# A change to a kernel

A Trainium2 kernel in raw Bass. Each change is traced through the code before it is run; then its result is given, and at the end why.

## The inputs

From the reference program:

~~~python
D_MODEL = 1024
BATCH = 1
SEQ = 512
DEPTH = 1
HEAD_DIM = 64
DIFF_HEADS = 4
DIFF_V_DIM = 2 * HEAD_DIM
DSA_HEADS = 4
DSA_LATENT = 128
DSA_V_DIM = 64
IDX_HEADS = 8
IDX_DIM = 32
DSA_TOPK_MAX = 256
MOBA_HEADS = 4
MOBA_BLOCK = 256
MOBA_TOPK_MAX = 3
N_BUCKETS = 32
MAX_DISTANCE = 128
N_BIAS_HEADS = DIFF_HEADS + DSA_HEADS + MOBA_HEADS
D_FF = 4 * D_MODEL
Q_BLOCK = 128
MOBA_Q_CHUNK = 32
EPS = 1e-6
A_Q = DIFF_HEADS * 2 * HEAD_DIM
A_K = DIFF_HEADS * 2 * HEAD_DIM
A_V = DIFF_HEADS * DIFF_V_DIM
B_Q = DSA_HEADS * DSA_LATENT
B_KV = DSA_LATENT
B_IQ = IDX_HEADS * IDX_DIM
B_IK = IDX_DIM
B_IW = IDX_HEADS
C_QKV = MOBA_HEADS * HEAD_DIM
G_COLS = 3 * D_MODEL
SPLIT_SIZES = (A_Q, A_K, A_V, B_Q, B_KV, B_IQ, B_IK, B_IW, C_QKV, C_QKV, C_QKV, G_COLS)
IN_COLS = A_Q + A_K + A_V + B_Q + B_KV + B_IQ + B_IK + B_IW + 3 * C_QKV + G_COLS
DEPTH_2 = 2
DEEPNORM_ALPHA = (2 * DEPTH_2) ** 0.25
DEEPNORM_BETA = (8 * DEPTH_2) ** -0.25
LN_EPS = 1e-5
CONV_CH = D_MODEL
def setup_inputs(seed=0):
    out = dict(first_inputs(seed))
    for name, value in second_inputs(seed + 1).items():
        if name != "x":
            out[name + "_2"] = value
    return out
def setup_inputs(seed=0):
    import zlib
    import numpy as np
    out = dict(_drawn_inputs(seed))
    spreads = {}
    factors = {'norm_mix': 4.771,
     'gate_b': 8.0,
     'diff_subln': 7.499,
     'dsa_kv_norm': 8.0,
     'norm_mlp': 3.163,
     'even_conv_b_2': 8.0,
     'even_conv_ln_g_2': 8.0,
     'even_conv_ln_b_2': 8.0,
     'even_ssm_conv_b_2': 8.0,
     'even_d_skip_2': 8.0,
     'even_ssm_norm_g_2': 8.0,
     'odd_head_norm_g_2': 8.0}
    for name, (base, spread) in spreads.items():
        noise = np.random.default_rng([zlib.crc32(name.encode()), seed]).standard_normal(out[name].shape)
        drawn = base * np.exp(spread * noise) if base else spread * noise
        out[name] = __import__('jax').numpy.asarray(drawn.astype(out[name].dtype))
    for name, factor in factors.items():
        out[name] = (out[name] * factor).astype(out[name].dtype)
    return out
~~~

## The kernel

This version passes the check below. Parts that the changes do not touch are left out, as marked.

~~~python
import math
from contextlib import ExitStack
import numpy as np
import concourse.bass as bass
from concourse import mybir
F32 = mybir.dt.float32
F32R = mybir.dt.float32r
ALU = mybir.AluOpType
ACT = mybir.ActivationFunctionType
AX = mybir.AxisListType
P = 128
D = 1024
# ... lines 13 to 24 left out
FC = FF // P
LAM_INIT = 0.8 - 0.6 * math.exp(0.0)
COL_AQ, COL_AK, COL_AV, COL_BQ = 0, 512, 1024, 1536
COL_BKV = 2048
COL_IQ = COL_BKV + 128
COL_IK = COL_IQ + 256
COL_IW = COL_IK + 32
COL_CQ = COL_IW + 8
COL_CK = COL_CQ + 256
COL_CV = COL_CK + 256
COL_G = COL_CV + 256
ALPHA = 4 ** 0.25
CONV_W = 31
SSM_CONV = 4
SSM_HEADS = 16
XBC = D + 2 * 2 * 128
XBC_C = XBC // P
EV_VAL, EV_GATE, EV_Z, EV_XBC, EV_DT = 0, D, 2 * D, 3 * D, 3 * D + XBC
GLA_HEADS = 4
GLA_C = 64
OD_Q, OD_K, OD_V, OD_G, OD_LOW = 0, 512, 1024, 2048, 3072
GLA_RANK = 16
MEM = 256
WC = 128
# ... lines 49 to 55 stand in the diff
TAIL = LEAD = 3
Q_PLACES = {1: (2, 5, 8, 10), 2: (1, 3, 5, 8, 10)}
OUT_ORDER = [(t + j, half) for t in (0, 2) for half in range(2) for j in range(2)]
O_LEAD = 8192
MOD_ROWS = (2, 3)
ADA_PLACES = tuple(4864 + 1024 * j for j in range(7)) + tuple(14848 + 1024 * j for j in range(6))
ADA_LATE = 40
STEPS = range(16)
XBC_ORDER = (0, 1, 2, 3, 8, 10, 4, 5, 6, 7, 9, 11)
XBC_FIRST = 10
def t5_bucket(n):
    n = np.maximum(n, 0)
    nf = np.maximum(n, 1).astype(np.float32)
    half = BUCKETS // 2
    large = half + (np.log(nf / np.float32(half)) / np.float32(math.log(128 / half)) * np.float32(half)).astype(np.int32)
    return np.where(n < half, n, np.minimum(large, BUCKETS - 1))
def shape_constants():
    i = np.arange(P)
    ident = np.eye(P, dtype=np.float32)
    upper = (i[:, None] <= i[None, :]).astype(np.float32)
    seg_mask = np.where(i[:, None] <= i[None, :], 0.0, NEG).astype(np.float32)
    again = np.tile((np.arange(S) % GLA_C != 0).astype(np.float32), (P, 1))
    causal = np.zeros((P, S), np.float32)
    causal[:, S - P:] = np.where(i[:, None] >= i[None, :], 0.0, NEG)
# ... lines 80 to 90 left out
        self.sem, self.name, self.known = sem, name, known
        self.count, self.marks = 0, {}
    def up(self, *mark, by=1):
        self.count += by
        if mark:
            self.marks[mark] = self.count
        return by
# ... lines 98 to 102 left out
    def wait_ge(self, progress, *mark):
        value = mark[0] if isinstance(mark[0], int) else progress.at(*mark)
        if value > self.seen.get(progress.name, 0):
            self.seen[progress.name] = value
            self.e.wait_ge(progress.sem, value)
class Ring:
    def __init__(self, name, bufs, rings, after=None):
        self.bufs, self.after, self.known = bufs, after, rings.known and rings.known[name]
        self.place, self.freed, self.n = {}, {}, 0
        self.holds, self.out, self.before = [None] * len(bufs), set(), {}
# ... lines 113 to 131 left out
        self.before[key] = progress.name, count
# ... lines 133 to 158 left out
class Unit:
    def __init__(self, name, m, dram, x="X", tokens=S, split=True, first=True, final=True, pair=False, out=None,
# ... lines 161 to 164 left out
        self.kc, self.cols = dram[0].shape[0] // P, sum(d.shape[1] for d in dram)
        self.n = self.raw = self.raw_before = self.high = self.high_before = self.room = None
        self.low = "dve"
# ... lines 168 to 170 left out
def columns_of(name, w, c0, cols, x, tokens=S, lead=False):
    return [Unit(name, m, [w[:, c0 + m * P:c0 + (m + 1) * P]], x, tokens, pair=lead and m == 0) for m in range(cols // P)]
def in_parts(name, parts, groups):
    return [Unit(name, m, [w[:, m * P:(m + 1) * P]], x, first=p == 0, final=p == len(parts) - 1, out=(name, m),
                 apart=group == groups[-1])
            for group in groups for p, (w, x) in enumerate(parts) for m in group]
def plan(A):
# ... lines 178 to 215 left out
    for j, name in enumerate(("b second", "b fill", "b third")):
# ... lines 217 to 229 left out
    def mlp(stage, w1, w2, x):
        plans[stage, "ff1"] = after_norm((stage, "ff1"), columns_of(("ff1", stage), w1, 0, FF, x))
        if stage == 0:
            for j, u in enumerate(ada[ADA_LATE:]):
# ... lines 234 to 246 left out
    plans["ev xbc"], plans["ev xbc end"] = units[:XBC_FIRST], units[XBC_FIRST:]
# ... lines 248 to 259 left out
    for n, u in enumerate(yout):
# ... lines 261 to 291 left out
    plans["gla low"] = [Unit("low", 0, [odd[:, OD_LOW:OD_LOW + GLA_RANK]], "X7")]
# ... lines 293 to 307 left out
    for name, us in plans.items():
        if name[-1] == "lead":
            first = every.index(us[0])
            for j, u in enumerate(us):
                u.high, u.room = HIGH_SLOTS + j, every[first - TAIL - 1]
            us[-1].raw = RAW_SLOTS
    for j, u in enumerate(plans["mod"][:len(ADA_PLACES)]):
        u.raw = RAW_SLOTS + 1 + j
    raw_users, high_users, raws, highs = {}, {}, 0, 0
    for n, u in enumerate(every):
# ... lines 318 to 320 left out
        if u.split and u.high is None:
            u.high, highs = highs % HIGH_SLOTS, highs + 1
        u.raw_before, raw_users[u.raw] = raw_users.get(u.raw), u
        if u.split:
            u.high_before, high_users[u.high] = high_users.get(u.high), u
    by_name = {(u.name, u.m): u for u in every}
    for u in every[by_name["cv", 0].n:by_name["gate", KC].n] + every[by_name["evv", 1].n:by_name["yout", KC - 1].n + 1]:
        u.low = "pool"
    plans["y lead"][1].low = plans["y lead"][2].low = "dve"
    plans["project parts"] = [project[:2]] + [[u] for u in project[2:]]
    return plans, every, by_name
def program(nc, A, out, schedule):
    ctx = ExitStack()
    with ctx:
# ... lines 335 to 342 left out
        low_by = {"dve": dve, "pool": pool}
# ... lines 344 to 373 left out
        lamb = sb("lamb", [P, 3 * P])
        modc = sb("modc", [P, 7 * KC])
        soft = sb("soft", [P, 64])
        gates = sb("gates", [P, 2, S])
        gbh = sb("gbh", [P, 24])
        ident = const[:, 0:P]
        upper = const[:, P:2 * P]
        seg_mask = const[:, 2 * P:3 * P]
        again = const[:, 3 * P:3 * P + S]
        causal = const[:, 3 * P + S:3 * P + 2 * S]
        flip = const[:, 3 * P + 2 * S:4 * P + 2 * S]
        banks = [ctx.enter_context(nc.psum_tensor(f"ps{i}", [P, 512], F32)) for i in range(8)]
        def area(off, *shape, r=False):
            n = int(np.prod(shape))
            assert off + n <= ARENA, (off, shape)
            v = (arena_r if r else arena)[:, off:off + n]
            if len(shape) == 2:
                v = v.rearrange("p (a b) -> p a b", a=shape[0])
            if len(shape) == 3:
                v = v.rearrange("p (a b c) -> p a b c", a=shape[0], b=shape[1])
            return v, off + n
        def chunks(a, kc, cols):
            return a[:, 0:kc * cols].rearrange("p (k c) -> p k c", k=kc)
        def flat(u, r):
# ... lines 398 to 403 stand in the diff
        att_out = Ring("att_out", banks[7:8], rings)
        att4 = Ring("att4", banks[4:8], rings)
        sq_rings = {}
        before = None
        EVEN_SQ = ("conv", "g0", "g1")
        for st in ("mix", "n0", "r0", "r1", "conv", "g0", "g1") + tuple((i, j) for i in (1, 2) for j in range(3)):
            if st not in EVEN_SQ[1:]:
                before = Ring(f"sq {st}", [sq[:, 0, :], sq[:, 1, :]], rings, after=before)
            sq_rings[st] = before
        gate_ring = Ring("gates", [gates[:, j, :] for j in range(2)], rings)
        ada_late_ring = Ring("ada late", [gates[:, j, 0:2 * P].rearrange("p (a b) -> p a b", a=2) for j in range(2)], rings)
        st_ring = Ring("soft", [soft[:, 4 * j:4 * j + 4] for j in range(8)], rings)
        xin, o1 = area(0, NT, D)
        packs, _ = area(o1, 6, P)
        pack_lists = [
            [("norm_mix", 8), ("gate_b", 24), ("norm_mlp", 8), ("norm_final", 8), ("diff_subln", 1),
             ("dsa_kv_norm", 1), ("ada_b", 48), ("c", 8)],
            [("even_conv_b_2", 8), ("even_conv_ln_g_2", 8), ("even_conv_ln_b_2", 8),
             ("even_ssm_conv_b_2", 12), ("even_ssm_norm_g_2", 8), ("even_ssm_conv_w_2", 48),
             ("odd_b_gate_2", 4), ("odd_head_norm_g_2", 2)],
            [("ln_g_2", 48), ("ln_b_2", 48)],
        ]
        col = {}
        for n, names in enumerate(pack_lists):
# ... lines 428 to 566 left out
        low, o = area(o, S)
# ... lines 568 to 586 left out
        def half_place(u, half):
            if u.apart:
                return lin if half == 0 or u.m == KC - 1 else att4, (*u.out, half), slice(0, HALF)
# ... lines 590 to 620 left out
        tap_slots |= {("xbc", m): 1 for m in XBC_ORDER[8:XBC_FIRST]} | {("xbc end",): 6}
        tap_slots |= {("scan", st): 3 if st < 14 else 2 if st == 14 else 0 for st in STEPS}
        out_items = plans["y lead"] + plans["y out"]
        tap_slots |= {("y out", i): 0 if isinstance(u, Step) else (4 if i < 12 else 3) if u.name != "yout" else 2 if i < 3 else 5
                      for i, u in enumerate(out_items)}
# ... lines 626 to 647 left out
        def sync_program(e):
# ... lines 649 to 656 left out
            for u in units:
# ... lines 658 to 668 left out
                for d in u.dram:
                    dst = chunks(raw_slots[u.raw][0], u.kc, u.cols)[:, :, c:c + d.shape[1]]
# ... lines 671 to 679 left out
        def tensor_program(e):
# ... lines 681 to 692 left out
                                            start=True, stop=True)
                        elif u.name == "dt":
                            last = e.transpose(b[:, j * 16:(j + 1) * 16], g[0:16, j * P:(j + 1) * P], ident[0:16, 0:16])
                        else:
                            last = e.transpose(b[:, j * P:(j + 1) * P], g[:, j * P:(j + 1) * P], ident)
                    last.then_inc(pe.sem, pe.up("turn", u.name, u.m))
                    gate_ring.free(pe, "turn", u.name, u.m)
            def bank_of(u):
                if not u.first:
                    return lin.of(*u.out)
                b, freed = lin.take(*u.out)
                w.wait_ge(*freed)
                return b
            def half_bank(u, half):
                ring, key, cols = half_place(u, half)
                if not u.first or half and not u.apart:
                    return ring.of(*key)[:, cols]
                b, freed = ring.take(*key)
                w.wait_ge(*freed)
                return b[:, cols]
            def tail_products(u, half):
                b, hs = half_bank(u, half), HALVES[half]
                hi, lo = chunks(high_flat(u), u.kc, u.cols), chunks(flat(u, 1), u.kc, u.cols)
                if half and not u.apart:
# ... lines 717 to 728 stand in the diff
                hs = HALVES[half]
                outs = [(lin.of(*u.out) if half else bank_of(u))[:, hs] for u in us]
                for k in range(KC):
# ... lines 732 to 741 stand in the diff
                lows = [(k, u, b) for k in range(KC) for u, b in zip(us, outs)]
                if us[0].room is None:
                    lows.sort(key=lambda v: v[1].n)
                for k, u, b in lows:
                    hi = chunks(high_flat(u), u.kc, u.cols)
                    _, xl = chunk_of(u, k)
                    w.wait_ge(dve, "xl", u.x, k, half)
                    last = e.matmul(b, hi[:, k, :], xl[:, hs], start=False, stop=k == KC - 1)
                    if half and k == KC - 1:
                        last.then_inc(pe.sem, pe.up("unit", u.n))
            def half_sums(st, half):
                hs = HALVES[half]
                if st in BLOCK_NORMS:
                    b, freed = att4.take("m", st, half)
                    w.wait_ge(*freed)
                    w.wait_ge(pool, "sums", st, KC - 2, half)
                    e.matmul(b[:, 0:HALF], ones[:, :], acc_s[:, hs], start=True, stop=False)
                    w.wait_ge(dve, "h", st, KC - 1, half)
                    e.matmul(b[:, 0:HALF], ones[:, :], hT[:, KC - 1, hs], start=False, stop=True).then_inc(
                        pe.sem, pe.up("m", st, half))
                b, freed = att4.take("q", st, half)
                w.wait_ge(*freed)
                w.wait_ge(dve, "sumq", st, KC - 2, half)
                e.matmul(b[:, 0:HALF], ones[:, :], acc_q[:, hs], start=True, stop=False)
                w.wait_ge(act, "sq", st, KC - 1, half)
                e.matmul(b[:, 0:HALF], ones[:, :], sq_rings[st].of(st, KC - 1, half)[:, hs], start=False, stop=True).then_inc(
                    pe.sem, pe.up("q", st, half))
                sq_rings[st].free(pe, st, KC - 1, half)
            def half_norm(st, tail, lead=None):
                for u in tail:
                    tail_products(u, 0)
                tail_products(tail[0], 1)
                half_sums(st, 0)
                for u in tail[1:]:
                    tail_products(u, 1)
                if lead:
                    lead_products(lead, 0, lambda: half_sums(st, 1), 2)
                    lead_products(lead, 1)
                else:
                    half_sums(st, 1)
            def products(us, part=None, ks=None):
                if ks is None:
                    ks = range(us[0].kc) if part is None else range(part * KC // 2, (part + 1) * KC // 2)
                outs = [(lin.of(*u.out) if ks[0] else bank_of(u))[0:u.cols, 0:u.tokens] for u in us]
                for k in ks:
# ... lines 787 to 798 stand in the diff
            def ada_total(m):
                b, freed = att_now[0].take("ada", m)
                w.wait_ge(*freed)
                w.wait_ge(dve, "ada sum", m)
                two_parts(b[:, 0:1], m)
            def two_parts(b, m):
                a = ada_place(m).of(m)
                e.matmul(b, a[:, 0, :], ones[:, 0:1], start=True, stop=False)
                e.matmul(b, a[:, 1, :], ones[:, 0:1], start=False, stop=True).then_inc(pe.sem, pe.up("ada", m))
                ada_place(m).free(pe, m)
            def mod_rows(b, i):
                k = MOD_ROWS[i]
                for h in range(2):
                    u = mods[2 * k + h]
                    w.wait_ge(d_raw[u.raw], "unit", u.n)
                    w.wait_ge(dve, "cond")
                    for j in range(KC):
                        at = i * 16 + h * KC + j
                        last = e.matmul(b[:, at:at + 1], flat(u, 0)[:, j * P:(j + 1) * P], cond[:, k, :], start=True, stop=True)
                last.then_inc(pe.sem, pe.up("mod rows", i))
            def memory_turn(li, k):
                b, freed = att_now[0].take("mem", li, k)
                w.wait_ge(*freed)
                w.wait_ge(d_mem[li], "mem")
# ... lines 823 to 914 left out
            for i, part in enumerate(plans["project parts"]):
# ... lines 916 to 945 left out
            for i in range(17):
                if i < 16:
                    h, qt = tiles[i]
                    for m in range(2):
                        rows = slice(DH * m, DH * (m + 1))
# ... lines 951 to 1004 left out
            def row_scores(name, h, qt):
                if name == "c":
                    rows = slice(DH * (h % 2), DH * (h % 2 + 1))
# ... lines 1008 to 1014 left out
            def moba_fill(i):
                for u in plans["moba", i]:
                    products([u], ks=range(0 if u.name == "branch" else KC // 2, u.kc))
# ... lines 1018 to 1021 left out
            def dsa_fill(j):
                for u in dsa_units[j]:
                    products([u], ks=range(0 if u.name == "branch" else KC // 2 if j == 2 else AHEAD, u.kc))
# ... lines 1025 to 1104 left out
            def scan_inputs(c, g):
                cs = slice(c * P, (c + 1) * P)
# ... lines 1107 to 1112 left out
            def scan_groups(c, g):
                cs = slice(c * P, (c + 1) * P)
# ... lines 1115 to 1143 left out
            run_units(plans["ev xbc end"][:1])
            scan_decay(1)
            run_units(plans["ev xbc end"][1:])
# ... lines 1147 to 1151 left out
                    scan_groups(0, 1)
                scan_output(st)
                if st == 0:
                    products(plans["scan", 1], 0)
                if q4 == 0:
                    scan_inputs(c, 1)
                    if c:
                        scan_groups(c, 1)
                elif c < NT - 1 and q4 == 1:
                    scan_state(c, 0)
                elif c < NT - 1 and q4 == 2:
                    scan_inputs(c + 1, 0)
                    scan_groups(c + 1, 0)
                elif c < NT - 1:
                    scan_state(c, 1)
                if st == STEPS[-1]:
                    products(plans["scan", st], ks=(4, 5))
                    group_sums(0)
                    products(plans["scan", st], ks=(6, 7))
                elif st:
                    products(plans["scan", st | 1], st % 2)
            lead = plans["y lead"]
            def group_products(k, low):
                for u in lead[:2]:
# ... lines 1176 to 1189 stand in the diff
            for k in range(2):
                group_products(k, True)
            group_sums(1)
            for k in range(2, 4):
                group_products(k, True)
            products(lead[2:], 0)
            run("gated")
            products(lead[:2], 1)
            products(lead[2:], 1)
            run("y out")
            run_units(plans["conv wait"][:1])
            m_sum, freed = att4.take("m", "conv")
            w.wait_ge(*freed)
            q_sum, freed = att4.take("q", "conv")
            w.wait_ge(*freed)
            w.wait_ge(pool, "sums", "conv", KC - 2)
            e.matmul(m_sum[:, :], ones[:, :], acc_s, start=True, stop=False)
            w.wait_ge(pool, "sumq", "conv", KC - 2)
            e.matmul(q_sum[:, :], ones[:, :], conv_q, start=True, stop=False)
            w.wait_ge(act, "conv out", KC - 1)
            e.matmul(m_sum[:, :], ones[:, :], conv[:, KC - 1, :], start=False, stop=True).then_inc(pe.sem, pe.up("m", "conv"))
            w.wait_ge(act, "sq", "conv", KC - 1)
            e.matmul(q_sum[:, :], ones[:, :], sq_rings["conv"].of("conv", KC - 1), start=False, stop=True).then_inc(
                pe.sem, pe.up("q", "conv"))
# ... lines 1214 to 1276 left out
            run("gla low")
            run("gla first")
            for hd in range(4):
# ... lines 1280 to 1282 left out
                w.wait_ge(act, "low", 0)
                e.matmul(b[:, :], wg2[0:GLA_RANK, hd * P:(hd + 1) * P], low[0:GLA_RANK, :], start=True, stop=True).then_inc(
# ... lines 1285 to 1297 left out
            for t in range(NT):
                ts_ = slice(t * P, (t + 1) * P)
# ... lines 1300 to 1317 left out
            for t in range(NT):
# ... lines 1319 to 1323 left out
                for half in range(2):
                    n = 2 * t + half
                    hs = slice(half * GLA_C, (half + 1) * GLA_C)
# ... lines 1327 to 1360 left out
            run((2, "q"))
            cross_attention(2)
            half_norm((2, 2), plans[(2, "ff2"), "tail"])
            for t, half in OUT_ORDER:
                b, freed = att4.take("out", t, half)
                w.wait_ge(*freed)
                w.wait_ge(act, "hb", (2, 2), half * 4 + 3, 2 * t // NT)
                for j in range(4):
                    last = e.transpose(b[:, j * P:(j + 1) * P], hT[:, half * 4 + j, t * P:(t + 1) * P], ident)
                last.then_inc(pe.sem, pe.up("out", t, half))
        def scalar_program(e):
            w = Once(e)
            turned = []
            rounded = [0]
            att_now = [att]
            def copy(o, i, *mark, scale=1.0):
                return e.activation(o, i, ACT.Copy, scale=scale).then_inc(act.sem, act.up(*mark))
            def round_ahead(n):
                while rounded[0] <= split_to[n]:
                    u = units[rounded[0]]
                    rounded[0] += 1
                    if u.split:
                        w.wait_ge(d_raw[u.raw], "unit", u.n)
                        if u.room:
# ... lines 1385 to 1391 stand in the diff
                    b = att_now[0].of("turn", u.name, u.m)
                    src = b[:, 0:u.tokens].rearrange("p (t c) -> p t c", c=P)
                    cols = slice(u.m * P, (u.m + 1) * P)
                    w.wait_ge(pe, "turn", u.name, u.m)
                    if u.name == "iw":
                        copy(iw, b[:, 0:32].rearrange("p (a b) -> p a b", a=NT), "iw",
                             scale=IDX_HEADS ** -0.5 * IDX_DIM ** -0.5)
                    elif u.name == "dt":
                        copy(dt_, b[:, 0:64], "dt raw")
                    elif u.name == "cv":
                        w.wait_ge(pool, "cv zero")
                        for par in range(2):
                            h = slice(par * DH, (par + 1) * DH)
                            e.activation(cv[:, :, 2 * u.m + par, h], src[:, :, h], ACT.Copy).then_inc(
                                act.sem, act.up("stored", u.name, u.m))
                    else:
                        dst = {"av": av, "ov": gv}.get(u.name, vv)
                        e.activation(dst[:, :, cols], src, ACT.Copy).then_inc(act.sem, act.up("stored", u.name, u.m))
                    att_now[0].free(act, "turn", u.name, u.m)
            def high_part(o, i, source, k, *marks):
                for progress, *mark in marks:
                    w.wait_ge(progress, *mark)
                e.activation(o, i, ACT.Copy).then_inc(act.sem, act.up("xh", source, k))
            def square(st, i, src, progress, *mark):
# ... lines 1416 to 1436 left out
            def moments(st, half):
                hs = HALVES[half]
                if st in BLOCK_NORMS:
                    b = att4.of("m", st, half)[:, 0:HALF]
                    w.wait_ge(pe, "m", st, half)
                    e.activation(mean[:, hs], b, ACT.Copy, scale=1.0 / D).then_inc(act.sem, act.up("mean", st, half))
# ... lines 1443 to 1459 left out
            def half_norm(st, tail, lead, high):
# ... lines 1461 to 1468 left out
                for k in range(2):
                    high(k, 0)
                square_half(tail[1], 1)
                for k in range(2, 4):
                    high(k, 0)
                square_half(tail[2], 1)
                at = 7 if lead else 5
                for k in range(4, at):
                    high(k, 0)
                moments(st, 1)
                if lead:
                    high(KC - 1, 0)
                root(st, 1)
                for k in range(at + (1 if lead else 0), KC):
                    high(k, 0)
                if lead:
                    round_ahead(lead[0].n)
                for k in range(KC):
                    high(k, 1)
# ... lines 1488 to 1497 left out
            def evacuate(u):
# ... lines 1499 to 1501 left out
                b = lin.of(*u.out)[0:u.cols, 0:u.tokens]
# ... lines 1503 to 1506 left out
                elif name in TURNED:
# ... lines 1508 to 1510 left out
                    copy(g[0:u.cols, 0:u.tokens], b, "turned", name, m)
# ... lines 1512 to 1514 left out
                elif name in ("kv", "ik", "low"):
                    w.wait_ge(pe, "unit", u.n)
                    copy({"kv": kvT, "ik": ik}.get(name, low[0:GLA_RANK, :]), b, name, m)
# ... lines 1518 to 1574 left out
            def ffn_part(st, m):
                w.wait_ge(pool if m % 2 else dve, "ffn", st, m)
                e.activation(ffn_high(m), ffn_h[:, m, :], ACT.Copy).then_inc(act.sem, act.up("xh", ("f", st, m // KC), m % KC))
            def memory_part(li, k):
                b = att_now[0].of("mem", li, k)
                w.wait_ge(pe, "mem", li, k)
                e.activation(mem_high[:, k:k + 2, :], b[:, :].rearrange("p (a b) -> p a b", a=2), ACT.Copy).then_inc(
                    act.sem, act.up("xh", ("mem", li), k))
                act.marks["xh", ("mem", li), k + 1] = act.count
            def run_steps(steps):
                steps = list(steps)
                while steps:
                    u = steps.pop(0)
                    if isinstance(u, Step):
                        if u.name != "ada end":
# ... lines 1590 to 1633 left out
            for i, part in enumerate(plans["project parts"]):
# ... lines 1635 to 1727 left out
            def merged_high(k):
                w.wait_ge(pool, "merged", KC + k)
                w.wait_ge(pe, *unit_mark("gate", 2 * KC - 1))
                e.activation(XH[:, k, :], merged[:, k, :], ACT.Copy, scale=0.5).then_inc(act.sem, act.up("xh", "X1", k))
# ... lines 1732 to 1743 left out
            def mlp(st, bias=None):
                run(((st, "ff1"), "lead"))
                for n, u in enumerate(plans[st, "ff1"]):
# ... lines 1747 to 1760 left out
            def final_high(k, half):
                hs = HALVES[half]
                w.wait_ge(dve, "h", "r1n", k, half)
                e.activation(XH[:, k, hs], hT[:, k, hs], ACT.Copy).then_inc(act.sem, high_done("X3", k, half))
# ... lines 1765 to 1797 left out
            nexts = dict(zip(plans["ev gv"] + plans["ev xbc"], plans["ev gv"][1:] + plans["ev xbc"] + plans["ev xbc end"]))
            for i, u in enumerate(plans["ev gv"]):
# ... lines 1800 to 1856 left out
            run_steps(plans["ev xbc end"][:1])
            scan_decay(1)
            conv_out("xbc end")
            run_steps(plans["ev xbc end"][1:])
# ... lines 1861 to 1911 left out
            def conv_high(k):
                w.wait_ge(dve, "u", k)
                w.wait_ge(pe, *unit_mark("z", KC - 1))
                e.activation(XH[:, k, :], conv[:, k, :], ACT.Copy, scale=0.5).then_inc(act.sem, act.up("xh", "X4", k))
# ... lines 1916 to 1926 left out
            def layer_high(st):
                def high(k, half):
# ... lines 1929 to 1932 left out
                return high
# ... lines 1934 to 1996 left out
            run("gla low")
# ... lines 1998 to 2016 left out
            for i in range(2):
# ... lines 2018 to 2022 left out
                w.wait_ge(dve, "to end", i)
                e.activation(to_end[:, i, :, :], to_end[:, i, :, :], ACT.Exp, scale=1.0 / 16.0).then_inc(
                    act.sem, act.up("to end", i))
# ... lines 2026 to 2062 left out
            def head_high(half):
                hs = HALVES[half]
                for k in range(KC):
                    w.wait_ge(dve, "gated", k, half)
                    w.wait_ge(pe, *unit_mark("og", KC - 1))
                    e.activation(XH[:, k, hs], gT[:, k, hs], ACT.Copy).then_inc(act.sem, high_done("X8", k, half))
# ... lines 2069 to 2091 left out
                if k:
                    mixer_high(k - 1)
                run((2, "norm", k))
            mixer_high(KC - 1)
            for n in range(3):
                layer_biases((2, 0))(n)
            run((2, "kv"))
            flush()
            run((2, "q"))
            cross_attention(2)
            half_norm((2, 2), plans[(2, "ff2"), "tail"], None, last_bias)
            for t, half in OUT_ORDER:
                if t % 2:
                    w.wait_ge(pe, "out", t, half)
                    copy(ot[:, t, half * 512:(half + 1) * 512], att4.of("out", t, half)[:, :], "out", t, half)
                    att4.free(act, "out", t, half)
        def vector_program(e):
            w = Once(e)
            lowered = [0]
            att_now = [att]
            first_of = {}
            def lower_ahead(n):
                while lowered[0] <= split_to[n]:
                    u = units[lowered[0]]
# ... lines 2116 to 2124 stand in the diff
            def add_square(st, i):
                if i:
                    w.wait_ge(act, "sq", st, i)
                    if i > 1:
                        w.wait_ge(dve, "sumq", st, i - 1)
                    acc = squares_of(st)
                    e.tensor_tensor(acc, acc, sq_rings[st].of(st, i), ALU.add).then_inc(dve.sem, dve.up("sumq", st, i))
                    sq_rings[st].free(dve, st, i)
            def residual(u, half=None):
                name, m, st = u.name, u.m, stage_of(u)
                hs = slice(0, S) if half is None else HALVES[half]
                ring, key, cols = (lin, u.out, hs) if half is None else half_place(u, half)
                b, h = ring.of(*key)[:, cols], hT[:, m, hs]
                mark = ("h", st, m) if half is None else ("h", st, m, half)
                w.wait_ge(pe, *(("half", u.n) if half == 0 else ("unit", u.n)))
                if st == "r0":
                    w.wait_ge(dve, "mod", 23)
                    e.scalar_tensor_tensor(out=h, in0=b, scalar=gate(0, m), in1=h, op0=ALU.mult, op1=ALU.add).then_inc(
                        dve.sem, dve.up(*mark))
                elif st == "r1":
                    w.wait_ge(dve, "mod", 47)
                    e.scalar_tensor_tensor(out=h, in0=b, scalar=gate(1, m), in1=h, op0=ALU.mult, op1=ALU.add).then_inc(
                        dve.sem, dve.up(*mark))
                else:
# ... lines 2149 to 2163 left out
            def half_norm(st, tail, lead, center, norm, low):
# ... lines 2165 to 2187 left out
                if lead:
                    for k in range(6):
                        low(k, 0)
                for k in range(3):
                    center(k, 1)
                if lead:
                    for k in range(6, KC):
                        low(k, 0)
# ... lines 2196 to 2199 left out
                if lead:
                    for k in range(KC):
                        low(k, 1)
                    lower_ahead(lead[0].n)
            def variance(st, half):
                if st in BLOCK_NORMS:
# ... lines 2206 to 2208 left out
                    e.scalar_tensor_tensor(out=rstd[:, hs], in0=att4.of("q", st, half)[:, 0:HALF], scalar=1.0 / D,
                                           in1=msq[:, hs], op0=ALU.mult, op1=ALU.subtract).then_inc(
# ... lines 2211 to 2298 left out
            def ada_sum(u):
                a, freed = ada_place(u.m).take(u.m)
                wt = chunks(flat(u, 0), KC, P)
# ... lines 2302 to 2315 left out
            def memory_part(li, k):
                b = att_now[0].of("mem", li, k)
                w.wait_ge(act, "xh", ("mem", li), k)
                e.tensor_tensor(mem_low[:, k:k + 2, :], b[:, :].rearrange("p (a b) -> p a b", a=2),
                                mem_high[:, k:k + 2, :].bitcast(F32), ALU.subtract).then_inc(
# ... lines 2321 to 2356 left out
            def mod_sum(k):
                for h in range(2):
# ... lines 2359 to 2361 left out
                    if k == 0:
                        e.tensor_scalar(mod_sums[h], flat(u, 0), cond[:, k, :], None, ALU.mult).then_inc(
                            dve.sem, dve.up("mod sum", u.m))
                    else:
                        w.wait_ge(dve, summed[h])
                        e.scalar_tensor_tensor(out=mod_sums[h], in0=flat(u, 0), scalar=cond[:, k, :], in1=mod_sums[h],
# ... lines 2368 to 2406 left out
            for k in range(KC):
# ... lines 2408 to 2410 left out
                e.scalar_tensor_tensor(out=XL[:, k, :], in0=sq_rings["n0"].of(k), scalar=shift(0, k), in1=XH[:, k, :].bitcast(F32),
                                       op0=ALU.add, op1=ALU.subtract).then_inc(dve.sem, dve.up("xl", "X0", k))
# ... lines 2413 to 2421 left out
            e.tensor_tensor(lam[:, 2:3], lam[:, 1:2], lam[:, 0:1], ALU.subtract).then_inc(dve.sem, dve.up())
# ... lines 2423 to 2581 left out
            def merged_low(k):
                w.wait_ge(pool, "merged", KC + k)
                w.wait_ge(act, "xh", "X1", k)
                e.scalar_tensor_tensor(out=XL[:, k, :], in0=merged[:, k, :], scalar=0.5, in1=XH[:, k, :].bitcast(F32),
                                       op0=ALU.mult, op1=ALU.subtract).then_inc(dve.sem, dve.up("xl", "X1", k))
# ... lines 2587 to 2609 left out
            def modulated_low(k, half):
# ... lines 2611 to 2613 left out
                e.scalar_tensor_tensor(out=XL[:, k, hs], in0=mlp_in[:, k, hs], scalar=shift(1, k),
                                       in1=XH[:, k, hs].bitcast(F32), op0=ALU.add, op1=ALU.subtract).then_inc(
# ... lines 2616 to 2638 left out
            def final_low(k, half):
# ... lines 2640 to 2642 left out
                e.tensor_tensor(XL[:, k, hs], hT[:, k, hs], XH[:, k, hs].bitcast(F32), ALU.subtract).then_inc(
# ... lines 2644 to 2655 left out
            def step_widths(taps):
# ... lines 2657 to 2670 left out
                e.scalar_tensor_tensor(out=sc1, in0=sc2, scalar=-1.0, in1=sc1, op0=ALU.add, op1=ALU.subtract).then_inc(
# ... lines 2672 to 2680 left out
                e.tensor_tensor(sc4, sc3, sc1, ALU.subtract).then_inc(dve.sem, dve.up("dt log"))
# ... lines 2682 to 2695 left out
            for i, u in enumerate(plans["ev gv"]):
# ... lines 2697 to 2733 left out
            def scan_output(st):
                c, q4 = divmod(st, 4)
                cs = slice(c * P, (c + 1) * P)
# ... lines 2737 to 2789 left out
            end_taps = slot_taps["xbc end",]
            run_steps(plans["ev xbc end"][:1])
# ... lines 2792 to 2800 left out
            run_steps(plans["ev xbc end"][1:])
# ... lines 2802 to 2852 left out
            def norm_of(st, src, g, fill, finish):
# ... lines 2854 to 2861 left out
                e.scalar_tensor_tensor(out=rstd, in0=b2[:, :], scalar=1.0 / D, in1=msq, op0=ALU.mult, op1=ALU.subtract).then_inc(
                    dve.sem, dve.up("var", st))
                att_now[0].free(dve, "q", st)
                def center(k):
                    e.tensor_tensor(src(k), src(k), mean, ALU.subtract).then_inc(dve.sem, dve.up("centered", st, k))
# ... lines 2867 to 2887 left out
            def conv_low(k):
                w.wait_ge(act, "xh", "X4", k)
                e.scalar_tensor_tensor(out=XL[:, k, :], in0=conv[:, k, :], scalar=0.5, in1=XH[:, k, :].bitcast(F32),
                                       op0=ALU.mult, op1=ALU.subtract).then_inc(dve.sem, dve.up("xl", "X4", k))
# ... lines 2892 to 2896 left out
            def block_norm(st, tail, lead):
                def center(k, half):
                    hs = HALVES[half]
                    w.wait_ge(act, "mean", st, half)
                    e.tensor_tensor(hT[:, k, hs], hT[:, k, hs], mean[:, hs], ALU.subtract).then_inc(
# ... lines 2902 to 2910 left out
                def low(k, half):
# ... lines 2912 to 2914 left out
                    e.scalar_tensor_tensor(out=XL[:, k, hs], in0=hT[:, k, hs], scalar=ln_column("ln_b_2", st, k),
                                           in1=XH[:, k, hs].bitcast(F32), op0=ALU.add, op1=ALU.subtract).then_inc(
                        dve.sem, low_done(NORMED[st], k, half))
                half_norm(st, tail, lead, center, norm, low)
            def cross_attention(stage):
# ... lines 2920 to 2939 left out
                for i, tile in enumerate(tiles):
# ... lines 2941 to 2958 left out
            run("gla low")
# ... lines 2960 to 2983 left out
            for i in range(2):
                w.wait_ge(dve, "one plus", i)
                e.scalar_tensor_tensor(out=exps[:, i, :, :], in0=sums_[:, i, :, :], scalar=-1.0, in1=exps[:, i, :, :],
                                       op0=ALU.add, op1=ALU.subtract).then_inc(dve.sem, dve.up("left", i))
# ... lines 2988 to 2994 left out
            for i in range(2):
                w.wait_ge(dve, "left over", i)
                e.tensor_tensor(logs[:, i, :, :], logs[:, i, :, :], exps[:, i, :, :], ALU.subtract).then_inc(dve.sem, dve.up("log", i))
            run(("gla gate", 2))
            for i in range(2):
                w.wait_ge(dve, "log", i)
                e.scalar_tensor_tensor(out=gates_[:, i, :, :], in0=gates_[:, i, :, :], scalar=0.0, in1=logs[:, i, :, :],
                                       op0=ALU.min, op1=ALU.subtract).then_inc(dve.sem, dve.up("gates", i))
# ... lines 3003 to 3009 left out
            for i in range(2):
                two = slice(2 * i, 2 * i + 2)
                w.wait_ge(dve, "dec")
                for hd in range(2 * i, 2 * i + 2):
                    e.tensor_tensor(to_end[:, i, hd % 2, :].rearrange("p (n c) -> p n c", c=GLA_C),
                                    dec[:, hd, :].unsqueeze(2).to_broadcast([P, 8, GLA_C]),
                                    bcs[:, hd, :].rearrange("p (n c) -> p n c", c=GLA_C), ALU.subtract).then_inc(
                        dve.sem, dve.up("to end", i))
# ... lines 3018 to 3022 left out
                w.wait_ge(act, "to end", i)
# ... lines 3024 to 3053 left out
            def head_low(half):
                hs = HALVES[half]
                for k in range(KC):
                    w.wait_ge(act, "xh", "X8", k, half)
                    w.wait_ge(dve, "gated", k, half)
                    e.tensor_tensor(XL[:, k, hs], gT[:, k, hs], XH[:, k, hs].bitcast(F32), ALU.subtract).then_inc(
                        dve.sem, low_done("X8", k, half))
            for t in range(NT):
                ts_ = slice(t * P, (t + 1) * P)
# ... lines 3063 to 3094 left out
            def mixer_low(k):
                w.wait_ge(act, "xh", "X9", k)
                w.wait_ge(dve, "norm", (2, 0), k)
                e.scalar_tensor_tensor(out=XL[:, k, :], in0=hT[:, k, :], scalar=ln_column("ln_b_2", (2, 0), k),
                                       in1=XH[:, k, :].bitcast(F32), op0=ALU.add, op1=ALU.subtract).then_inc(
                    dve.sem, dve.up("xl", "X9", k))
            norm_of((2, 0), lambda k: hT[:, k, :], lambda k: ln_column("ln_g_2", (2, 0), k),
                    lambda k: run((2, "norm", k)), mixer_low)
            run((2, "kv"))
            run((2, "q"))
            cross_attention(2)
            block_norm((2, 2), plans[(2, "ff2"), "tail"], None)
            for t, half in OUT_ORDER:
                if t % 2 == 0:
                    w.wait_ge(pe, "out", t, half)
                    e.tensor_copy(ot[:, t, half * 512:(half + 1) * 512], att4.of("out", t, half)[:, :]).then_inc(
                        dve.sem, dve.up("out", t, half))
                    att4.free(dve, "out", t, half)
        def gpsimd_program(e):
            w = Once(e)
            lowered = [0]
            def lower_ahead(n):
                while lowered[0] <= split_to[n]:
                    u = units[lowered[0]]
# ... lines 3119 to 3130 stand in the diff
                    if i > 1:
                        w.wait_ge(pool, pool.count)
                    elif st in BEFORE:
                        w.wait_ge(dve, "norm", BEFORE[st], KC - 1)
                    else:
                        w.wait_ge(act, "sq", st, 0)
                    e.tensor_tensor(acc_s, src(0) if i == 1 else acc_s, src(i), ALU.add).then_inc(pool.sem, pool.up("sums", st, i))
            def add_input_half(u, half):
                st, hs = stage_of(u), HALVES[half]
                w.wait_ge(dve, "h", st, u.m, half)
                w.wait_ge(pool, "sums", st, u.m - 1, half) if u.m > KC - TAIL else w.wait_ge(pool, "sums", st, u.m - 1)
                e.tensor_tensor(acc_s[:, hs], acc_s[:, hs], hT[:, u.m, hs], ALU.add).then_inc(
                    pool.sem, pool.up("sums", st, u.m, half))
            def block_norm(st, tail):
                for u in tail[:2]:
                    lower_ahead(u.n)
                    add_input_half(u, 0)
                lower_ahead(tail[2].n)
                for u in tail[:2]:
                    add_input_half(u, 1)
            def evacuate(u):
                name, m = u.name, u.m
                if not u.final:
                    return
# ... lines 3155 to 3216 left out
            for j, name in enumerate(("even_dt_bias_2", "even_a_log_2", "even_d_skip_2")):
# ... lines 3218 to 3241 left out
            following = dict(zip(plans["ev gv"] + plans["ev xbc"], plans["ev gv"][1:] + plans["ev xbc"] + plans["ev xbc end"]))
            for i, u in enumerate(plans["ev gv"]):
# ... lines 3244 to 3273 left out
            run_steps(plans["ev xbc end"][:1])
            conv_inputs("xbc end")
            run_steps(plans["ev xbc end"][1:])
# ... lines 3277 to 3293 left out
            for i, u in enumerate(out_items):
# ... lines 3295 to 3316 left out
            run("gla low")
# ... lines 3318 to 3385 left out
~~~

## The check

Each version is built for the chip and then run in the instruction-level simulator with its race detector on. The run must end, and the outputs must be finite and agree with the reference within bounds. A version can fail by a data race, a semaphore race, a deadlock, NaN or inf, wrong values, a read of memory that it has not written, or a refusal by the build. The simulator fills memory that was never written with NaN and refuses most reads of bytes that still belong to an earlier tile. The race detector takes semaphore waits and drains, with what follows from them, as order. Queue order serves between TensorE's matmuls and transposes, except in the row-tile case below; on another engine it does not order a compute instruction's write after an earlier compute instruction's read, whatever the distance. It also counts as data races, when nothing orders them, two engines on one PSUM bank and 32-partition quadrant, reads included; two matmuls from different row tiles of one tiling mode into one bank and quadrant; and two Pool instructions in which different Q7 cores both read or both write the same 16 partitions, the cores being counted from each operand's start partition. A wait on an engine's compute instruction covers its earlier compute instructions. Most reads of SBUF or PSUM bytes last written under another tensor's name are refused, padding included.

## Change 1, to the kernel above

~~~diff
--- before.py
+++ after.py
@@ -49,7 +49,8 @@
 RAW_SLOTS = 5
 HIGH_SLOTS = 3
 SPLIT_AHEAD = HIGH_SLOTS - 1
-LOW_PIECE = 256
+HIGH_PIECE = 512
+LOW_PIECE = {"pool": 256, "dve": 512}
 ARENA = 25728
 HALF = S // 2
 HALVES = (slice(0, HALF), slice(HALF, S))
@@ -398,6 +399,11 @@
             return raw_slots[u.raw][r][:, 0:u.kc * u.cols]
         def high_flat(u):
             return high_slots[u.high][:, 0:u.kc * u.cols]
+        def pieces(u, size):
+            end = u.kc * u.cols
+            return enumerate(slice(c, min(c + size, end)) for c in range(0, end, size))
+        def piece_of(u, k, size):
+            return ((k + 1) * u.cols - 1) // size
         lin = Ring("lin", banks[0:4], rings)
         att = Ring("att", banks[4:8], rings)
         att3 = Ring("att3", banks[4:7], rings, after=att)
@@ -717,12 +723,12 @@
                     w.wait_ge(dve, "h", stage_of(u), u.m, 0)
                 for k in range(u.kc):
                     xh, xl = chunk_of(u, k)
-                    w.wait_ge(act, "high", u.n)
+                    w.wait_ge(act, "high", u.n, piece_of(u, k, HIGH_PIECE))
                     w.wait_ge(act, "xh", u.x, k)
                     e.matmul(b, hi[:, k, :], xh[:, hs], start=u.first and k == 0, stop=False)
                     w.wait_ge(dve, "xl", u.x, k)
                     e.matmul(b, hi[:, k, :], xl[:, hs], start=False, stop=False)
-                    w.wait_ge(low_by[u.low], "low", u.n)
+                    w.wait_ge(low_by[u.low], "low", u.n, piece_of(u, k, LOW_PIECE[u.low]))
                     last = e.matmul(b, lo[:, k, :], xh[:, hs], start=False, stop=u.final and k == u.kc - 1)
                 last.then_inc(pe.sem, pe.up(*(("unit", u.n) if half else ("half", u.n))))
             def lead_products(us, half, sums=None, sums_at=4):
@@ -732,10 +738,10 @@
                     for u, b in zip(us, outs):
                         hi, lo = chunks(high_flat(u), u.kc, u.cols), chunks(flat(u, 1), u.kc, u.cols)
                         xh, _ = chunk_of(u, k)
-                        w.wait_ge(act, "high", u.n)
+                        w.wait_ge(act, "high", u.n, piece_of(u, k, HIGH_PIECE))
                         w.wait_ge(act, "xh", u.x, k, half)
                         e.matmul(b, hi[:, k, :], xh[:, hs], start=k == 0, stop=False)
-                        w.wait_ge(low_by[u.low], "low", u.n)
+                        w.wait_ge(low_by[u.low], "low", u.n, piece_of(u, k, LOW_PIECE[u.low]))
                         e.matmul(b, lo[:, k, :], xh[:, hs], start=False, stop=False)
                     if sums and k == sums_at:
                         sums()
@@ -787,12 +793,12 @@
                     for u, b in zip(us, outs):
                         hi, lo = chunks(high_flat(u), u.kc, u.cols), chunks(flat(u, 1), u.kc, u.cols)
                         xh, xl = chunk_of(u, k)
-                        w.wait_ge(act, "high", u.n)
+                        w.wait_ge(act, "high", u.n, piece_of(u, k, HIGH_PIECE))
                         w.wait_ge(act, "xh", u.x, k)
                         e.matmul(b, hi[:, k, :], xh, start=u.first and k == 0, stop=False)
                         w.wait_ge(dve, "xl", u.x, k)
                         e.matmul(b, hi[:, k, :], xl, start=False, stop=False)
-                        w.wait_ge(low_by[u.low], "low", u.n)
+                        w.wait_ge(low_by[u.low], "low", u.n, piece_of(u, k, LOW_PIECE[u.low]))
                         last = e.matmul(b, lo[:, k, :], xh, start=False, stop=u.final and k == u.kc - 1)
                         if k == u.kc - 1:
                             last.then_inc(pe.sem, pe.up("unit", u.n))
@@ -1176,14 +1182,14 @@
                     b = lin.of(*u.out) if k or low else bank_of(u)
                     hi, lo = chunks(high_flat(u), u.kc, u.cols), chunks(flat(u, 1), u.kc, u.cols)
                     xh, xl = chunk_of(u, k)
-                    w.wait_ge(act, "high", u.n)
+                    w.wait_ge(act, "high", u.n, piece_of(u, k, HIGH_PIECE))
                     if low:
                         w.wait_ge(dve, "xl", u.x, k)
                         e.matmul(b[:, :], hi[:, k, :], xl, start=False, stop=False)
                     else:
                         w.wait_ge(act, "xh", u.x, k)
                         e.matmul(b[:, :], hi[:, k, :], xh, start=k == 0, stop=False)
-                        w.wait_ge(low_by[u.low], "low", u.n)
+                        w.wait_ge(low_by[u.low], "low", u.n, piece_of(u, k, LOW_PIECE[u.low]))
                         e.matmul(b[:, :], lo[:, k, :], xh, start=False, stop=False)
             for k in range(4):
                 group_products(k, False)
@@ -1385,7 +1391,9 @@
                             w.wait_ge(pe, "unit", u.room.n)
                         if u.high_before:
                             w.wait_ge(pe, "unit", u.high_before.n)
-                        e.activation(high_flat(u), flat(u, 0), ACT.Copy).then_inc(act.sem, act.up("high", u.n))
+                        for n, s in pieces(u, HIGH_PIECE):
+                            e.activation(high_flat(u)[:, s], flat(u, 0)[:, s], ACT.Copy).then_inc(
+                                act.sem, act.up("high", u.n, n))
             def flush():
                 while turned:
                     u = turned.pop(0)
@@ -2116,9 +2124,11 @@
                     lowered[0] += 1
                     if u.split and u.low == "dve":
                         w.wait_ge(d_raw[u.raw], "unit", u.n)
-                        w.wait_ge(act, "high", u.n)
-                        e.tensor_tensor(flat(u, 1), flat(u, 0), high_flat(u).bitcast(F32), ALU.subtract).then_inc(
-                            dve.sem, dve.up("low", u.n))
+                        low, raw_, high = flat(u, 1), flat(u, 0), high_flat(u).bitcast(F32)
+                        for n, s in pieces(u, LOW_PIECE["dve"]):
+                            w.wait_ge(act, "high", u.n, (s.stop - 1) // HIGH_PIECE)
+                            e.tensor_tensor(low[:, s], raw_[:, s], high[:, s], ALU.subtract).then_inc(
+                                dve.sem, dve.up("low", u.n, n))
             def low_part(o, i, high, source, k):
                 w.wait_ge(act, "xh", source, k)
                 e.tensor_tensor(o, i, high.bitcast(F32), ALU.subtract).then_inc(dve.sem, dve.up("xl", source, k))
@@ -3119,12 +3129,11 @@
                     lowered[0] += 1
                     if u.split and u.low == "pool":
                         w.wait_ge(d_raw[u.raw], "unit", u.n)
-                        w.wait_ge(act, "high", u.n)
                         low, raw_, high = flat(u, 1), flat(u, 0), high_flat(u).bitcast(F32)
-                        for c in range(0, u.kc * u.cols, LOW_PIECE):
-                            s = slice(c, min(c + LOW_PIECE, u.kc * u.cols))
+                        for n, s in pieces(u, LOW_PIECE["pool"]):
+                            w.wait_ge(act, "high", u.n, (s.stop - 1) // HIGH_PIECE)
                             e.tensor_tensor(low[:, s], raw_[:, s], high[:, s], ALU.subtract).then_inc(
-                                pool.sem, pool.up("low", u.n))
+                                pool.sem, pool.up("low", u.n, n))
             def add_input(st, i, src, *mark):
                 if i:
                     w.wait_ge(act if st == "conv" else dve, *mark, i)
~~~

### Trace

1. The diff in order.
- Constants: `HIGH_PIECE = 512` is new, and `LOW_PIECE` becomes a dict, 256 for pool and 512 for dve.
- `pieces` and `piece_of` are new helpers over `u.kc * u.cols`.
- `tail_products`, `lead_products`, `products` and `group_products`: the waits on "high" and "low" gain a piece index. Semaphores of act, dve and pool; buffers are the high slots and raw slot part 1.
- `round_ahead` on ScalarE: one activation becomes one per 512 columns, each with its own increment.
- `lower_ahead` on VectorE: one subtraction becomes one per 512 columns, with a high wait inside the loop.
- `lower_ahead` on Pool: the high wait moves inside the loop, and the marks gain `n`.

2. The helpers for a full unit, kc = 8, cols = 128, end = 1024. `pieces(u, 512)` gives (0, 0:512) and (1, 512:1024). `pieces(u, 256)` gives n = 0..3 ending at 256, 512, 768, 1024. `piece_of(u, k, 512)`: k=0 gives 127//512 = 0, k=3 gives 511//512 = 0, k=4 gives 639//512 = 1, k=7 gives 1023//512 = 1. For 256: k=0 and 1 give 0, k=2 gives 383//256 = 1, k=7 gives 3. Each result names the piece that holds the last column of chunk k, so the `- 1` is right at the boundaries.

3. Can a narrow unit ask for a mark that does not exist? "low" has 16 columns: end = 128, one piece 0:128, and k=7 gives 127//512 = 0. A 32-column unit ends at 256: with size 256, k=7 gives 255//256 = 0. An 8-column unit ends at 64, piece 0. The largest index asked is (end-1)//size, and the range produces exactly that many pieces plus one. A width that does not divide the size makes a chunk straddle two pieces; the later piece is named, and the earlier one was issued first by the same engine. A wait on an engine's compute instruction covers its earlier compute instructions. No missing key follows.

4. The marks. `up(*mark)` stores `self.marks[mark] = self.count`. Before, Pool's repeated `("low", u.n)` overwrote itself and kept the last count; now `("low", u.n, 0..3)` keep counts c+1..c+4. Act's are `("high", u.n, 0)` and `(…, 1)`. In `Once.wait_ge` the first mark item is a string, so `progress.at` is used and the tuple has three parts on both sides. The body of `at` is left out; the waiters and producers printed use equal tuples. `Once` drops waits already seen by value, and counts only grow, so a dropped wait was already met.

5. ScalarE's writes: `high_flat(u)[:, s]` from `flat(u, 0)[:, s]`. The waits on d_raw, `u.room` and `u.high_before` stand before the loop and cover both pieces. Is the WAR on the high slot still closed? `u.high_before`'s unit mark is raised by TensorE at `k == u.kc - 1`. At that k TensorE has waited for high piece 1 and the last low piece. The last low piece comes after all reads of that high slot on the low engine. So the new write to the slot follows all its readers. The two activations touch disjoint columns, and neither reads the other's output.

6. VectorE's loop: n=0, s = 0:512, wait high (512-1)//512 = 0; n=1, s = 512:1024, wait high 1023//512 = 1. Each subtraction reads only columns whose high piece is awaited. The bitcast view keeps 4-byte elements, so the slice has the same columns. All operands are in SBUF starting at partition 0, as the three flat views are full-partition. The removed wait on `("high", u.n)` is replaced for every piece.

7. Pool's loop: stops 256, 512, 768, 1024 give high pieces 0, 0, 1, 1. Slice 512:768 lies in high piece 1, awaited. The Q7 cores: every operand starts at partition 0, so core k serves the same 16 partitions in each instruction, and no cross-core read arises.

8. TensorE reading while a later piece is being written. At k=3, `hi[:, 3, :]` is columns 384:512 and `lo[:, 3, :]` the same; ScalarE may be writing 512:1024 and Pool 512:768. The bytes are disjoint in SBUF. The Trainium skill's SBUF page says engines have their own ports apart from the Vector/GpSimd pair, whose lock only blocks, so overlap in time is not a fault. At k=4, high piece 1 and low piece 1 (dve) or 2 (pool: 639//256 = 2) are awaited.

9. Partial ranges. `group_products` runs k = 0..3 high, then low with `hi` only; the `xl` branch waits for the high piece too. Later `products(lead[:2], 1)` does k = 4..7 and waits for the final pieces, then raises the unit mark. `ks=(4, 5)` then `(6, 7)` ends at k=7 likewise. `lead_products` puts `hi` in its second loop without a high wait, but its first loop ran all k for every unit, so piece 1 is already awaited. In `tail_products` half 0 awaits everything, half 1 repeats.

10. Raw slot reuse by DMA. The exact wait in `sync_program` is left out. If a unit mark of TensorE orders it, that mark follows the last low piece, which follows all reads of raw part 0 on ScalarE and on the low engine. Other users of the old two-part marks are not printed.

11. Deadlock: no TensorE wait asks for more than the last piece, which the old wait asked for. Producers wait on the same units as before, and Vector and Pool wait for a subset first and the same total at the end. No new cycle arises. No space is added and no PSUM access changes.

12. Weighing. No fault is found in printed lines. The riskiest new access is TensorE's read of `lo[:, 4, :]` while later pieces are still being written, closed by `piece_of(u, k, LOW_PIECE[u.low])` naming the piece holding column 639. The slot reuse rests on the last k, which awaits the last pieces. What remains is an unprinted user of the old marks. The forecast is a pass.

Verdict before the run: it passes the check (chance of passing: 91 in 100).

### Result

The version deadlocked.

~~~text
DeadlockException: Deadlock detected!
simulate(): machine quiescent with 72 timeline(s) still parked — deadlock:
  core 0 I-11042: parked on SemWait { wait: SyncWait { sync_type: semaphore, id: 101, ant_name: Some("s_act"), wait_mode: sem_ge_imm, wait_value: Some(485), wait_reg: None }, receive_overhead_ns: 35 }
  core 0 I-14369: parked on SemWait { wait: SyncWait { sync_type: semaphore, id: 101, ant_name: Some("s_act"), wait_mode: sem_ge_imm, wait_value: Some(469), wait_reg: None }, receive_overhead_ns: 29 }
[cut]
~~~

## Trying a fix

The message shows two instructions parked on `s_act`, at 485 and 469; the rest is cut. The fault is a name that the change reuses. `round_ahead(n)` and both `lower_ahead(n)` test `split_to[n]` at the head of their `while`, and the new `for n, s in pieces(...)` inside it rebinds that parameter. After a split unit of 1024 columns, `n` is 1 on ScalarE and VectorE and 3 on Pool, so the next test uses `split_to[1]` or `split_to[3]`. Past the first units the loop then stops after one lowered or rounded unit, short of the bound asked for. Pieces are issued later in their queues than planned, likely behind waits that need TensorE to have used them. A repair has to keep the parameter intact: another loop name at all three places.

~~~diff
--- before.py
+++ after.py
@@ -1392,7 +1392,7 @@
                         if u.high_before:
                             w.wait_ge(pe, "unit", u.high_before.n)
-                        for n, s in pieces(u, HIGH_PIECE):
+                        for piece, s in pieces(u, HIGH_PIECE):
                             e.activation(high_flat(u)[:, s], flat(u, 0)[:, s], ACT.Copy).then_inc(
-                                act.sem, act.up("high", u.n, n))
+                                act.sem, act.up("high", u.n, piece))
             def flush():
                 while turned:
@@ -2126,8 +2126,8 @@
                         w.wait_ge(d_raw[u.raw], "unit", u.n)
                         low, raw_, high = flat(u, 1), flat(u, 0), high_flat(u).bitcast(F32)
-                        for n, s in pieces(u, LOW_PIECE["dve"]):
+                        for piece, s in pieces(u, LOW_PIECE["dve"]):
                             w.wait_ge(act, "high", u.n, (s.stop - 1) // HIGH_PIECE)
                             e.tensor_tensor(low[:, s], raw_[:, s], high[:, s], ALU.subtract).then_inc(
-                                dve.sem, dve.up("low", u.n, n))
+                                dve.sem, dve.up("low", u.n, piece))
             def low_part(o, i, high, source, k):
                 w.wait_ge(act, "xh", source, k)
@@ -3131,8 +3131,8 @@
                         w.wait_ge(d_raw[u.raw], "unit", u.n)
                         low, raw_, high = flat(u, 1), flat(u, 0), high_flat(u).bitcast(F32)
-                        for n, s in pieces(u, LOW_PIECE["pool"]):
+                        for piece, s in pieces(u, LOW_PIECE["pool"]):
                             w.wait_ge(act, "high", u.n, (s.stop - 1) // HIGH_PIECE)
                             e.tensor_tensor(low[:, s], raw_[:, s], high[:, s], ALU.subtract).then_inc(
-                                pool.sem, pool.up("low", u.n, n))
+                                pool.sem, pool.up("low", u.n, piece))
             def add_input(st, i, src, *mark):
                 if i:
~~~

With `piece` as the loop name, each `while` again compares with the `split_to[n]` of its caller, so units are rounded and lowered at their planned places. The pieces, marks and increments stay as the change made them, and no space is added. TensorE's waits still name the piece that holds the last column of each chunk. What remains is an unprinted wait that the deadlock hid; the build got past every mark lookup, which makes that less likely. Chance of passing: 93 in 100.

The patched version passed the check.

The pass confirms that keeping the parameter `n` intact removes the deadlock; the patched version was not run on a chip. It cures the fault and adds no wait, and the split into pieces with its finer waits stays, so nothing is given up. That the loop stopped short of its bound, and that the late pieces stood behind waits needing TensorE, rested on left-out lines, the building of `split_to` among them, and stays unproven. The three renames ran together, so none is proven alone.

## Why change 1 failed

The rule is Python scoping, read from the code: a function has one binding per name, so a `for` target equal to a parameter replaces the caller's value for the rest of the call, including the next test of the enclosing `while`. Before the change, ScalarE and VectorE had no inner loop and Pool's used `c`, so the bound survived.

A chip would hang too: ScalarE, VectorE and Pool run their queues in order, as TensorE does its matmuls, and these semaphore waits are in the program itself, so a cyclic wait is never met.

The trace in hindsight. Steps 5, 6 and 7 traced the bodies of the new `for n, s in pieces(...)` loops but never returned to the enclosing `while rounded[0] <= split_to[n]:` or `while lowered[0] <= split_to[n]:`. Running one call for two units, say with `n` = 40, would have shown the second test reading another bound. The kernel prints the parameter and the `while`, and the added lines of the diff print the new loop.

In step 11, "No new cycle arises" is false. "Producers wait on the same units as before" compared what is waited for, but not where in each queue the splitting instructions are issued, and that place had moved. Step 12 is wrong that what remains is an unprinted user of the old marks: the fault stands in printed lines. Step 4 checked that mark tuples match and not when they are produced.

The arithmetic of `pieces` and `piece_of` in steps 2 and 3 holds up.

To carry over. When a change adds a loop variable inside a function, check that its name is not a parameter or variable whose old value is still read later in the call, as by an enclosing `while` condition, and run any outer loop for a second trip. In a look-ahead helper a wrong bound shifts where instructions stand in the queue, which can deadlock even if every wait value is right.
